# A change to a kernel

A Trainium2 kernel in raw Bass. Each change is traced through the code before it is run; then its result is given, and at the end why.

## The inputs

From the reference program:

~~~python
D_MODEL = 1024
BATCH = 1
SEQ = 512
DEPTH = 2
N_A_LAYERS = DEPTH // 2
N_B_LAYERS = DEPTH - N_A_LAYERS
EPS = 1e-6
A_HEADS = 8
A_DK = 128
A_DV = 256
A_QK_W = A_HEADS * A_DK
A_V_W = A_HEADS * A_DV
A_CONV_CH = 2 * A_QK_W + A_V_W
A_IN_W = A_CONV_CH + A_V_W + 2 * A_HEADS
CONV_W = 4
CHUNK = 64
B_Q_HEADS = 32
B_KV_HEADS = 4
B_GROUP = B_Q_HEADS // B_KV_HEADS
B_HD = 64
B_W = B_Q_HEADS * B_HD
B_KV_W = B_KV_HEADS * B_HD
WINDOW = 128
BLOCK = 128
N_BUCKETS = 32
MAX_DIST = 128
N_MIXERS = 2
POOL_WINDOWS = (2, 4, 8, 16)
N_POOL_GROUPS = len(POOL_WINDOWS)
POOL_GROUP_DIM = D_MODEL // N_POOL_GROUPS
CONV_KERNEL = 31
D_FF = ((8 * D_MODEL // 3 + 255) // 256) * 256
RMS_EPS = 1e-6
LN_EPS = 1e-5
FFN_RESIDUAL_WEIGHT = 0.5
N_POOL_LAYERS = len(range(0, DEPTH, N_MIXERS))
N_CONV_LAYERS = len(range(1, DEPTH, N_MIXERS))
_drawn_inputs = setup_inputs
def setup_inputs(seed=0):
    out = dict(first_inputs(seed))
    for name, value in second_inputs(seed + 1).items():
        if name != "x":
            out[name + "_2"] = value
    return out
def setup_inputs(seed=0):
    import zlib
    import numpy as np
    out = dict(_drawn_inputs(seed))
    spreads = {}
    factors = {'a_norm': 2.756,
     'a_o_gain': 4.891,
     'kv_norm': 8.0,
     'k_gain': 8.0,
     'b_norm': 8.0,
     'b_q_gain': 8.0,
     'b_sinks': 64.0,
     'pool_b_2': 200.0,
     'conv_b_pw1_2': 200.0,
     'conv_b_dw_2': 200.0,
     'conv_ln_b_2': 200.0,
     'conv_b_pw2_2': 200.0,
     'norm_g_2': 8.0,
     'ffn_w_in_2': 4.272,
     'ffn_w_out_2': 4.262,
     'pool_w_2': 2.956,
     'pool_scale_2': 32.184,
     'conv_w_pw1_2': 35.339,
     'conv_w_dw_2': 35.662,
     'conv_ln_g_2': 64.0,
     'conv_w_pw2_2': 26.998}
    for name, (base, spread) in spreads.items():
        noise = np.random.default_rng([zlib.crc32(name.encode()), seed]).standard_normal(out[name].shape)
        drawn = base * np.exp(spread * noise) if base else spread * noise
        out[name] = __import__('jax').numpy.asarray(drawn.astype(out[name].dtype))
    for name, factor in factors.items():
        out[name] = (out[name] * factor).astype(out[name].dtype)
    return out
~~~

## The kernel

This version passes the check below. Parts that the changes do not touch are left out, as marked.

~~~python
import math
from contextlib import ExitStack
import numpy as np
import concourse.bass as bass
from concourse import mybir
F32 = mybir.dt.float32
F32R = mybir.dt.float32r
ACT = mybir.ActivationFunctionType
ALU = mybir.AluOpType
P = 128
D = 1024
T = 512
KC = D // P
TC = T // P
A_HEADS, A_DK, A_DV, TAPS = 8, 128, 256, 4
A_QK_W, A_V_W = A_HEADS * A_DK, A_HEADS * A_DV
A_Z0 = 2 * A_QK_W + A_V_W
A_AB0 = A_Z0 + A_V_W
A_PAIRS = A_HEADS // 2
B_HEADS, B_KV, B_HD = 32, 4, 64
B_W, B_KV_W = B_HEADS * B_HD, B_KV * B_HD
WINDOW = 128
BUCKETS, MAX_DIST = 32, 128
FF = 2816
# ... lines 25 to 31 stand in the diff
TILE = 2048
MASKED = -1e30
EPS, LN_EPS = 1e-6, 1e-5
A_BODY = "IIIIIIOO"
A_TILES = "IIII" + A_BODY * (A_PAIRS - 1) + "IIOO"
B_STEPS = B_HEADS // 4
B_TILES = "II" + "IIO" * (B_STEPS - 1) + "O"
FF_TILES = "II" + "IIO" * (FF_STEPS - 1) + "O"
TILES = A_TILES + "II" + B_TILES
# ... lines 41 to 50 left out
T_PW1 = len(TILES)
TILES += "I" * 8
T_PW2 = len(TILES)
# ... lines 54 to 57 left out
CHUNK_CREDIT, SPLIT_CREDIT, IN_CREDIT, OUT_CREDIT = 1, 2, 4, 8
def chunks_before(t):
    return sum(CHUNKS[k] for k in TILES[:t])
def in_before(t):
    return 2 * TILES[:t].count("I")
# ... lines 63 to 66 left out
def at(f, t, i, period):
    return f(t) if i is None else i * (f(t + period) - f(t)) + f(t)
class Marks:
    def __init__(self, sem, names):
        self.sem, self.names = sem, names
        self.n, self.pos, self.next = len(names), {x: k for k, x in enumerate(names)}, 0
# ... lines 73 to 83 left out
    def before(self, eng, name, i=0):
# ... lines 85 to 93 left out
PARAMS = {}
# ... lines 95 to 100 left out
        PARAMS[name] = row
# ... lines 102 to 105 left out
        PARAMS[name] = row
        row += n
_place()
def build(nc, x, a_norm, a_w_in, a_conv, a_A_log, a_dt_bias, a_o_gain, a_w_out, kv_norm, w_kv,
# ... lines 110 to 113 left out
    with ctx:
        def sb(name, shape, dt=F32, into=ctx):
            return into.enter_context(nc.sbuf_tensor(name, shape, dt))
        def sem(name):
            return ctx.enter_context(nc.semaphore(name))
# ... lines 119 to 126 left out
        cols = sb("cols", [P, 5 * P])
        ident = sb("ident", [P, P])
        ones = sb("ones", [P, P])
# ... lines 130 to 134 left out
        block_mask = sb("block_mask", [P, LEVELS + 1, BK])
        eps = sb("eps", [P, 4])
# ... lines 137 to 147 left out
        with ExitStack() as s:
            n_sq = sb("n_sq", [P, 2, T], into=s)
            n_sum = sb("n_sum", [P, T], into=s)
            n_rb = sb("n_rb", [P, T], into=s)
            n_rstd = sb("n_rstd", [P, T], into=s)
            n_h = sb("n_h", [P, 2, T], into=s)
        with ExitStack() as s:
            sb("below_setup", [P, NORM_COLS], into=s)
            param_rows = sb("param_rows", [P, 5, P], into=s)
            x_tok = sb("x_tok", [P, TC, D], into=s)
# ... lines 158 to 179 left out
        binv_T, binv = b_wide[:, 0, 0:8 * BK], b_wide[:, 0, 8 * BK:16 * BK]
        bprod = b_wide[:, 1, 0:8 * BK]
        hinv, hprod = masked[:, 0, 0:16 * BK], masked[:, 1, 0:16 * BK]
# ... lines 183 to 205 left out
            f_hid = sb("f_hid", [P, 2, T], into=s)
            pool_g = sb("pool_g", [P, 4, TC, 256], into=s)
            pool_bs = sb("pool_bs", [P, KC], into=s)
            sb("above_b", [P, B_COLS - 4 * T - 4 * TC * 256 - KC], into=s)
            band = sb("band", [P, 4, TC, P + 2 * POOL_PAD], into=s)
        with ExitStack() as s:
            sb("below_d", [P, NORM_COLS], into=s)
# ... lines 213 to 224 stand in the diff
        rel_scratch = nc.dram_tensor("rel_scratch", [B_HEADS, 3 * P], F32, kind="Internal").ap()
        rel_band = bass.AP(tensor=rel_scratch.tensor, offset=0, ap=[[3 * P, B_HEADS], [1, P], [1, 2 * P]])
        gate_scratch = nc.dram_tensor("gate_scratch", [2, A_HEADS, T], F32, kind="Internal").ap()
        gate_rows = [bass.AP(tensor=gate_scratch.tensor, offset=u * A_HEADS * T, ap=[[T, A_HEADS], [0, P], [1, T]])
                     for u in range(2)]
        ps = ctx.enter_context(nc.psum_tensor("ps", [P, 8, T], F32))
        raw_loaded = [sem("raw_loaded0"), sem("raw_loaded1")]
# ... lines 232 to 234 left out
        in_free = sem("in_free")
# ... lines 236 to 239 left out
        sq_ready, sum_ready, stat_ready = sem("sq_ready"), sem("sum_ready"), sem("stat_ready")
        root_ready, inv_ready, wide_ready, bcast_ready, rstd_ready = (
            sem("root_ready"), sem("inv_ready"), sem("wide_ready"), sem("bcast_ready"), sem("rstd_ready"))
        hf_ready, h_hi_ready, h_ready = sem("hf_ready"), sem("h_hi_ready"), sem("h_ready")
        x_loaded, rows_clear, rows_loaded, small_loaded = (
            sem("x_loaded"), sem("rows_clear"), sem("rows_loaded"), sem("small_loaded"))
        cols_ready, x_ready = sem("cols_ready"), sem("x_ready")
        setup_pe, rel_ready, rel_stored = sem("setup_pe"), sem("rel_ready"), sem("rel_stored")
        rel_chain = sem("rel_chain")
        gate_stored, gate_loaded = sem("gate_stored"), sem("gate_loaded")
        SMALL = 16 * 5
# ... lines 251 to 259 stand in the diff
        out_stored, y_ready, y_pe = sem("out_stored"), sem("y_ready"), sem("y_pe")
        def col(name, k):
            c = PARAMS[name] + k
            return cols[:, c:c + 1]
        def cols256(w, c):
            return w[:, c].rearrange("(k p) n -> p k n", p=P)
        def rows256(w, r):
            return w[r, :].rearrange("(k p) n -> p k n", p=P)
        def load(sp, t, src, i=None, period=0):
            sp.wait_ge(lo_done, at(lambda u: u - 2 + SPLIT_CREDIT + 1, t, i, period))
            n = 1024 if len(src.shape) == 3 and src.shape[1] == 2 else 256
            dst = w_raw[:, t % 2].rearrange("p (k n) -> p k n", n=n)
            sp.dma_start(dst, src).then_inc(raw_loaded[t % 2], 16)
        def round_tile(act, t, i=None, period=0):
            act.wait_ge(raw_loaded[t % 2], at(lambda u: 16 * (u // 2 + 1), t, i, period))
            if t >= 2 or i is not None:
                act.wait_ge(chunk_done, at(lambda u: chunks_before(u - 1) + CHUNK_CREDIT, t, i, period))
            nc.scalar.activation(w_hi[:, t % 2], w_raw[:, t % 2], ACT.Copy).then_inc(hi_done, 1)
        def split_tile(dve, t, i=None, period=0):
            dve.wait_ge(hi_done, at(lambda u: u + 1, t, i, period))
            nc.vector.tensor_tensor(w_lo[:, t % 2], w_raw[:, t % 2], w_hi[:, t % 2].bitcast(F32),
                                    ALU.subtract).then_inc(lo_done, 1)
        def arriving(pe, h_from, wh, wl, banks):
            for k in range(KC):
                pe.wait_ge(h_ready, h_from + k + 1)
                for c in range(2):
                    w, dst = slice(k * 256 + c * P, k * 256 + c * P + P), ps[:, banks[c]]
                    nc.tensor.matmul(dst, wh[:, w], h_hi[:, k], start=k == 0, stop=False)
                    nc.tensor.matmul(dst, wh[:, w], h_lo[:, k], start=False, stop=False)
                    ins = nc.tensor.matmul(dst, wl[:, w], h_hi[:, k], start=False, stop=k == KC - 1)
                    if k == KC - 1:
                        ins.then_inc(chunk_done, 1)
        def products(dst, terms):
            for k, (wh, wl, xh, xl) in enumerate(terms):
                last = k == len(terms) - 1
                nc.tensor.matmul(dst, wh, xh, start=(k == 0), stop=False)
                nc.tensor.matmul(dst, wh, xl, start=False, stop=False)
                m = nc.tensor.matmul(dst, wl, xh, start=False, stop=last)
            return m
        def pe_tile(pe, t, i=None, period=0, h_from=None, all_free=False, between=None):
            kind, slot = TILES[t], t % 2
            pe.wait_ge(lo_done, at(lambda u: u + 1 + SPLIT_CREDIT, t, i, period))
            wh, wl = w_hi[:, slot], w_lo[:, slot]
            if kind == "I":
                bank = 2 * ((in_before(t) // 2) % 2)
                pe.wait_ge(in_free, at(in_before, t, i, period) + (IN_CREDIT if all_free else IN_CREDIT - 2))
                if h_from is not None:
                    arriving(pe, h_from, wh, wl, (bank, bank + 1))
                    return
                for c in range(2):
                    terms = []
                    for k in range(KC):
                        w = slice(k * 256 + c * P, k * 256 + c * P + P)
                        terms.append((wh[:, w], wl[:, w], h_hi[:, k], h_lo[:, k]))
                    products(ps[:, bank + c], terms).then_inc(chunk_done, 1)
                    if c == 0 and between is not None:
                        between()
            else:
                pe.wait_ge(pair_ready, at(lambda u: pairs_before(u) + 1, t, i, period))
                buf = pairs_before(t) % 2
                for n in range(8):
                    pe.wait_ge(out_free, at(out_before, t, i, period) + (n - 4 + OUT_CREDIT + 1))
                    terms = []
                    for k in range(2):
                        w = slice(k * D + n * P, k * D + n * P + P)
                        terms.append((wh[:, w], wl[:, w], a_hi[:, buf, k], a_lo[:, buf, k]))
                    products(ps[:, 4 + n % 4], terms).then_inc(chunk_done, 1)
        def add_chunks(dve, t, ns, i=None, period=0, scale=1.0, bias=None, stat=None):
            for n in ns:
                dve.wait_ge(chunk_done, at(chunks_before, t, i, period) + (n + 1 + CHUNK_CREDIT))
                src = ps[:, 4 + n % 4]
                if bias is not None:
                    ins = nc.vector.scalar_tensor_tensor(xT[:, n], src, col(bias, n), xT[:, n], ALU.add, ALU.add)
                else:
                    ins = nc.vector.scalar_tensor_tensor(xT[:, n], src, scale, xT[:, n], ALU.mult, ALU.add)
                ins.then_inc(out_free, 1)
                if stat is not None and n >= 2:
                    dve_sum(dve, stat, n - 1)
        def wait_chunk(eng, t, c, i=None, period=0):
            eng.wait_ge(chunk_done, at(chunks_before, t, i, period) + (c + 1 + CHUNK_CREDIT))
        def out_added(eng, t, n):
            eng.wait_ge(out_free, out_before(t) + n + 1 + OUT_CREDIT)
        def in_all_free(eng, t, i=None, period=0):
            eng.wait_ge(in_free, at(in_before, t, i, period) + IN_CREDIT)
        def out_all_free(eng, t, i=None, period=0):
            eng.wait_ge(out_free, at(out_before, t, i, period) + OUT_CREDIT)
        def act_squares(act, m, ready, src=None):
            for n in range(KC):
                ready(act, n)
                if n >= 2:
                    act.wait_ge(sum_ready, 7 * m + n - 1)
                elif m and n == 1:
                    act.wait_ge(stat_ready, m)
                elif m:
                    act.wait_ge(sum_ready, 7 * m)
                nc.scalar.activation(n_sq[:, n % 2], (xT if src is None else src)[:, n], ACT.Square).then_inc(sq_ready, 1)
        def pe_sums(pe, m, t, bank=6):
            out_all_free(pe, t)
            pe.wait_ge(total_ready, m + 1 if m < LN_STAT else m)
            for c in range(TC):
                ins = nc.tensor.matmul(ps[:, bank, c:c + 1], n_sum[:, c * P:c * P + P], ones[:, 0:1], start=True, stop=True)
            ins.then_inc(stat_ready, 1)
        def pe_stat(pe, m, t):
            pe_sums(pe, m, t)
            pe_spread(pe, m)
        def pe_spread(pe, m):
            pe.wait_ge(wide_ready, SPREAD.index(m) + 1)
            for c in range(TC):
                ins = nc.tensor.matmul(ps[:, 7, c * P:c * P + P], n_rb[:, c * P:c * P + P], ident[:],
                                       start=True, stop=True)
            ins.then_inc(bcast_ready, 1)
        def act_root(act, m, e=0, bank=6):
# ... lines 372 to 378 stand in the diff
            dve.wait_ge(sq_ready, 8 * m + n + 1)
            if n > 1:
                dve.wait_ge(sum_ready, 7 * m + n)
# ... lines 382 to 388 stand in the diff
        def dve_widen(dve, m):
            dve_inverse(dve, m)
            dve.wait_ge(inv_ready, m + 1)
            nc.vector.tensor_copy(n_rb[:].rearrange("p (c q) -> p c q", q=P),
                                  tok[:, 4:8].rearrange("p (c o) -> p c o", o=1).to_broadcast([P, TC, P])
                                  ).then_inc(wide_ready, 1)
        def dve_copied(dve, m):
            dve.wait_ge(bcast_ready, SPREAD.index(m) + 1)
# ... lines 397 to 406 stand in the diff
            if meanwhile is not None:
                meanwhile(dve)
            if copied:
                dve_copied(dve, m)
            else:
                dve.wait_ge(bcast_ready, SPREAD.index(m) + 1)
        def dve_h(dve, m, q, gain, prev_tile=None):
            rstd = n_rstd[:] if m in COPIED else ps[:, 7]
            if prev_tile is not None:
                wait_chunk(dve, prev_tile, 1)
            for n in range(KC + 1):
# ... lines 418 to 422 left out
                if n >= 1:
                    dve.wait_ge(h_hi_ready, 8 * q + n)
                    nc.vector.tensor_tensor(h_lo[:, n - 1], n_h[:, (n - 1) % 2],
                                            h_hi[:, n - 1].bitcast(F32), ALU.subtract).then_inc(h_ready, 1)
        def act_h(act, q, after={}):
            for n in range(KC):
                act.wait_ge(hf_ready, 8 * SCALED.index(q) + n + 1)
                nc.scalar.activation(h_hi[:, n], n_h[:, n % 2], ACT.Copy).then_inc(h_hi_ready, 1)
                if n in after:
                    after[n]()
        def act_gained(act, m, q, t, gain, last=None):
            for n in range(KC):
                out_added(act, t, n)
                nc.scalar.activation(h_hi[:, n], xT[:, n], ACT.Copy, scale=col(*gain(n))).then_inc(h_hi_ready, 1)
                if n == KC - 1 and last is not None:
                    round_tile(act, last)
                if n >= 2:
                    act.wait_ge(sum_ready, 7 * m + n - 1)
                else:
                    act.wait_ge(stat_ready, m)
                nc.scalar.activation(n_sq[:, n % 2], xT[:, n], ACT.Square).then_inc(sq_ready, 1)
        def dve_gained(dve, q, gain, add):
            for n in range(KC + 1):
                if n < KC:
                    add(n)
                if n >= 1:
                    dve.wait_ge(h_hi_ready, 8 * q + n)
                    nc.vector.scalar_tensor_tensor(h_lo[:, n - 1], xT[:, n - 1], col(*gain(n - 1)),
                                                   h_hi[:, n - 1].bitcast(F32), ALU.mult, ALU.subtract
                                                   ).then_inc(h_ready, 1)
        def gp_sums(pool, m):
            pool.wait_ge(stat_ready, m)
            for n in range(1, KC):
                pool.wait_ge(sq_ready, 8 * m + n + 1)
                if n > 1:
                    pool.wait_ge(sum_ready, 7 * m + n)
                ins = nc.gpsimd.tensor_tensor(n_sum[:], n_sq[:, 0] if n == 1 else n_sum[:], n_sq[:, n % 2], ALU.add)
                if n < KC - 1:
                    ins.then_inc(sum_ready, 2 if n == 1 else 1)
                else:
                    ins.then_inc(total_ready, 1)
        NA = len(A_BODY)
        heads = (0, 1)
        lv = range(1, LEVELS)
        ROWS = [slice(BK * n, BK * n + BK) for n in range(4)]
# ... lines 468 to 597 left out
        def pe_filler(pe, tiles, i=None, period=0, h_from=None):
            def parts():
                for u in tiles:
                    pe.wait_ge(lo_done, at(lambda w: w + 1 + SPLIT_CREDIT, u, i, period))
                    wh, wl = w_hi[:, u % 2], w_lo[:, u % 2]
                    if h_from is not None and u == tiles[0]:
                        pe.wait_ge(in_free, in_before(u) + IN_CREDIT)
# ... lines 605 to 608 left out
                    for c in range(2):
                        pe.wait_ge(in_free, at(in_before, u, i, period) + (c - 1 + IN_CREDIT))
                        for k in range(KC):
                            w, dst = slice(k * 256 + c * P, k * 256 + c * P + P), ps[:, c]
# ... lines 613 to 760 left out
        def act_take_q(act, c, i):
# ... lines 762 to 770 left out
            nc.scalar.activation(conv_in[:, c % 2, TAPS - 1:], ps[:, c % 2], ACT.Copy).then_inc(in_free, 1)
# ... lines 772 to 796 left out
        def act_a(act, i):
            fn = nc.scalar.activation
            last = last_pair(i)
            def take_z(c):
                t, r, period = a_tile_at(c // 2, i)
                wait_chunk(act, t, c % 2, r, period)
                fn(z_gate[:, c], ps[:, c % 2], ACT.Copy).then_inc(in_free, 1)
# ... lines 804 to 815 left out
            for c in (2, 3, 0, 1):
                a_pe.wait(act, f"ss{c}", i)
                e, scale = (1, 1.0 / A_DK) if c < 2 else (2, 1.0 / 64)
# ... lines 819 to 825 left out
            for a in heads:
                a_gp.wait(act, f"msk{a}", i)
                for c in range(TC):
                    ins = fn(decay[:, a, c * P:c * P + P], masked[:, a, c * P:c * P + P], ACT.Exp,
                             bias=gate["neg_cum"][:, c, bass.ds(i * 2 + a, 1)])
# ... lines 831 to 880 left out
            for a in heads:
                for d in range(2):
                    a_dve.wait(act, f"gt{a}{d}", i)
                    fn(a_hi[:, a, d], z_gate[:, 2 * a + d], ACT.Copy).then_inc(a_hi_ready, 1)
# ... lines 885 to 895 left out
        def dve_pair(dve, t, src, i=None, period=0):
            buf = pairs_before(t) % 2
            for d in range(2):
                dve.wait_ge(a_hi_ready, at(lambda u: 2 * pairs_before(u), t, i, period) + (d + 1))
                ins = nc.vector.tensor_tensor(a_lo[:, buf, d], src[:, d], a_hi[:, buf, d].bitcast(F32), ALU.subtract)
            ins.then_inc(pair_ready, 1)
        def dve_tap(dve, c, j, i, n=None):
            v = nc.vector
            if j == 0:
# ... lines 905 to 908 left out
                dve.wait_ge(in_free, at(in_before, t, r, period) + (2 + IN_CREDIT))
            w = (0, 8)[c == 2] if c < 4 else 16 + c - 4
            step = 2 if c < 4 else 4
            for u in range(2):
                src = conv_in[:, u, j:j + T]
                row = PARAMS["a_conv"] + j * 32 + w + u
                tap = cols[:, row:row + 1] if n is not None else cols[:, bass.ds(i * step + (row + step), 1)]
                dst = qkv[:, c + u]
# ... lines 917 to 939 left out
        def dve_a(dve, i):
# ... lines 941 to 954 left out
            for c in (2, 3, 0, 1):
                a_act.wait(dve, f"rs{c}", i)
                dst = qn[:, c] if c < 2 else qkv[:, c]
# ... lines 958 to 1129 left out
        def act_kv(act):
            fn = nc.scalar.activation
            round_tile(act, T_KV + 1)
            for c in range(4):
                wait_chunk(act, T_KV + c // 2, c % 2)
                fn(kvf[:, c], ps[:, c], ACT.Copy).then_inc(in_free, 1)
                if c < 2:
                    act.wait_ge(in_free, in_before(T_KV) + c + 1 + IN_CREDIT)
# ... lines 1138 to 1201 left out
        def pe_b(pe, j, pp):
# ... lines 1203 to 1206 left out
            def scores(b):
# ... lines 1208 to 1213 left out
                else:
                    b_dve.wait(pe, f"add{b - 1}{pp}", j)
# ... lines 1216 to 1272 left out
        def act_q_take(act, c, t, i, j, pp):
            wait_chunk(act, t, c, i, NB)
            q_act.done(f"sq{c}{pp}", nc.scalar.activation(q_sq[:, c], ps[:, c], ACT.Square))
            nc.scalar.activation(q_cur[:, 1 - pp, c], ps[:, c], ACT.Copy).then_inc(in_free, 1)
        def act_z_take(act, c, t, i, pp):
            wait_chunk(act, t, c, i, NB)
            nc.scalar.activation(zb_gate[:, 1 - pp, c], ps[:, c], ACT.Silu).then_inc(in_free, 1)
# ... lines 1280 to 1286 left out
        def act_b(act, j, pp):
# ... lines 1288 to 1324 left out
            for c in range(2):
                b_dve.wait(act, f"gt{c}{pp}", j)
                fn(a_hi[:, pp, c], zb_gate[:, pp, c], ACT.Copy).then_inc(a_hi_ready, 1)
# ... lines 1328 to 1416 left out
        def ff_silu(act, t, c, i=None):
            act.wait_ge(in_free, at(in_before, t, i, 6) + (c + 1 + IN_CREDIT))
            nc.scalar.activation(f_gate[:, c], f_gate[:, c], ACT.Silu).then_inc(f_silu, 1)
        def gp_gated(pool, f, s, i=None):
            for c in range(2):
                pool.wait_ge(f_silu, f_count(f, s, c, i))
                nc.gpsimd.tensor_tensor(f_gate[:, c], f_gate[:, c], n_rstd[:], ALU.mult).then_inc(f_gated, 1)
# ... lines 1424 to 1428 left out
        def ff_round(act, f, t, i=None):
            for c in range(2):
                act.wait_ge(in_free, at(in_before, t, i, 6) + (c + 3 + IN_CREDIT))
                buf = a_buf(f, t)
                nc.scalar.activation(a_hi[:, buf, c], f_hid[:, c], ACT.Copy).then_inc(a_hi_ready, 1)
# ... lines 1434 to 1457 left out
        def ff_scale(dve, t, c, i=None):
            wait_chunk(dve, t, c, i, 6)
            nc.vector.tensor_tensor(f_gate[:, c], ps[:, c], n_rstd[:], ALU.mult).then_inc(in_free, 1)
        def ff_product(dve, f, t, s, i=None):
            n = pairs_before(a_tile(f, t))
            dve.wait_ge(pair_ready, n if i is None else i * 2 + n)
            for c in range(2):
                wait_chunk(dve, t + 1, c, i, 6)
                dve.wait_ge(f_gated, f_count(f, s, c, i))
                nc.vector.tensor_tensor(f_hid[:, c], f_gate[:, c], ps[:, 2 + c], ALU.mult).then_inc(in_free, 1)
        def ff_pair(dve, f, t, i=None):
            u = a_tile(f, t)
            base, buf = pairs_before(u), pairs_before(u) % 2
            for d in range(2):
                n = 2 * base + d + 1
                dve.wait_ge(a_hi_ready, n if i is None else i * 4 + n)
# ... lines 1474 to 1512 left out
        def gp_pool_consts(pool):
# ... lines 1514 to 1521 left out
            for g in range(4):
# ... lines 1523 to 1535 left out
                step(pool.affine_select(out=band[:, g], in_=band[:, g], compare_op=ALU.is_ge, fill=0.0,
                                        base=half - POOL_PAD - 1, pattern=[[0, TC], [1, width_]],
# ... lines 1538 to 1544 left out
        def pe_pool(pe, q):
            mm = nc.tensor.matmul
            wh, wl = w_hi[:, T_POOL % 2], w_lo[:, T_POOL % 2]
            def by_matrix(g):
# ... lines 1549 to 1551 left out
                for c in range(TC):
# ... lines 1553 to 1557 left out
                    ins = products(ps[:, POOL_BANK[g] + c // 2, (c % 2) * 256:(c % 2) * 256 + 256], terms)
                ins.then_inc(pool_g_made, 1)
            def pooled(g):
                pe.wait_ge(pool_g_out, (1, 3, 3, 4)[g])
                for n in (2 * g, 2 * g + 1):
                    pe.wait_ge(out_free, out_before(T_POOL) + (n - 4 + OUT_CREDIT + 1))
                    dst = ps[:, 4 + n % 4]
                    src = lambda c: pool_g[:, g, c, (n % 2) * P:(n % 2) * P + P]
                    for c in range(TC):
                        mm(dst[:, c * P:c * P + P], src(c), band[:, g, c, POOL_PAD:POOL_PAD + P],
                           start=c == 0, stop=False)
                    for c in range(TC):
                        if c:
                            ins = mm(dst[:, c * P - POOL_PAD:c * P], src(c), band[:, g, c, 0:POOL_PAD],
                               start=False, stop=c == TC - 1)
                        if c < TC - 1:
                            mm(dst[:, c * P + P:c * P + P + POOL_PAD], src(c), band[:, g, c, POOL_PAD + P:],
# ... lines 1575 to 1582 left out
            pe_sums(pe, POOL_STAT, T_POOL, bank=4)
# ... lines 1584 to 1589 left out
        def act_pool_out(act, g):
            act.wait_ge(pool_g_made, g + 1)
            act.wait_ge(inv_ready, POOL_STAT + 1)
            for c in range(TC):
                b = POOL_BANK[g] + c // 2
                ins = nc.scalar.activation(pool_g[:, g, c], ps[:, b, (c % 2) * 256:(c % 2) * 256 + 256],
                                           ACT.Copy, scale=tok[:, 4 + c:5 + c])
            ins.then_inc(pool_g_out, 1)
        def act_pool(act, q):
            act_root(act, POOL_STAT, bank=4)
            for g in range(4):
                act_pool_out(act, g)
                for n in (2 * g, 2 * g + 1):
                    act.wait_ge(pool_step, 1)
                    act.wait_ge(h_ready, 8 * q + n + 1)
                    nc.scalar.activation(xT[:, n], xT[:, n], ACT.Identity, bias=pool_bs[:, n:n + 1]).then_inc(pool_biased, 1)
        def dve_pool(dve, q, gain):
            v = nc.vector
            b, c = PARAMS["pool_b"], PARAMS["pool_scale"]
            v.tensor_tensor(pool_bs[:], cols[:, b:b + KC], cols[:, c:c + KC], ALU.mult).then_inc(pool_step, 1)
            dve_inverse(dve, POOL_STAT)
            split_tile(dve, T_POOL + 1)
            def add(n):
                wait_chunk(dve, T_POOL, n)
                dve.wait_ge(pool_biased, n + 1)
                v.scalar_tensor_tensor(xT[:, n], ps[:, 4 + n % 4], col("pool_scale", n), xT[:, n], ALU.mult,
                                       ALU.add).then_inc(out_free, 1)
            dve_gained(dve, q, gain, add)
        NC = 2
        glu_act = sem("glu_act")
# ... lines 1620 to 1671 stand in the diff
            round_tile(act, t + 2, i, NC)
            for c in range(2):
                wait_chunk(act, t + 1, c, i, NC)
                act.wait_ge(in_free, at(in_before, t, i, NC) + (2 * c - 2 + IN_CREDIT))
# ... lines 1676 to 1696 stand in the diff
                                                          scale=col("ln_g", n)))
            def rounded(n):
                ln_act.wait(act, f"s{n}")
                buf = pairs_before(T_PW2 + n // 2) % 2
                nc.scalar.activation(a_hi[:, buf, n % 2], dw_y[:, n], ACT.Copy).then_inc(a_hi_ready, 1)
            for n in (0, 1):
                silu(n)
                rounded(n)
            round_tile(act, T_PW2 + 1)
# ... lines 1706 to 1710 left out
            for s in (2, 3):
                wait_chunk(act, T_PW2 + s - 2, 7)
                rounded(2 * s)
                rounded(2 * s + 1)
                round_tile(act, T_PW2 + s)
            round_tile(act, T_PW2 + 4)
        def dve_glu(dve, base, i=None):
            v, t = nc.vector, T_PW1 + base
            for c in range(2):
                n = base + c
                wait_chunk(dve, t, c, i, NC)
                dve.wait_ge(glu_act, n + 1 if i is None else i * 2 + (n + 1))
                g = glu[:, n:n + 1] if i is None else glu[:, bass.ds(i * 2 + n, 1)]
                bias = col("pw1_b", n) if i is None else cols[:, bass.ds(i * 2 + (PARAMS["pw1_b"] + n), 1)]
                src = ps[:, c:c + 1, :]
                v.scalar_tensor_tensor(g[:, :, DW_PAD:DW_PAD + T], src, bias, glu_s[:, c:c + 1], ALU.add,
# ... lines 1727 to 1735 stand in the diff
                return cols[:, r + KC - 2:r + KC - 1] if i is None else cols[:, bass.ds(i * 2 + r, 1)]
            before = KC // 2 - 1
            for j in range(PE_TAPS, DW):
                if t is not None and j == (PE_TAPS + DW) // 2:
                    split_tile(dve, t + 1, i, NC)
                for c in range(2):
                    n = KC - 2 + c
                    y = dw_y[:, n:n + 1] if i is None else dw_y[:, bass.ds(i * 2 + c, 1)]
                    src = (glu[:, n:n + 1] if i is None else glu[:, bass.ds(i * 2 + c, 1)])[:, :, j:j + T]
                    tap = pc(PARAMS["dw"] + j * KC + c)
                    if j == PE_TAPS:
                        ins = v.tensor_scalar(y, src, tap, pc(PARAMS["dw_b"] + c), ALU.mult, ALU.add)
                    else:
                        done = 2 * (j - PE_TAPS) + c - 1
                        dve.wait_ge(dw_step, before * DW_STEPS + done if i is None else i * DW_STEPS + done)
                        ins = v.scalar_tensor_tensor(y, src, tap, y, ALU.mult, ALU.add)
                    ins.then_inc(dw_step, 1)
        def dve_taps_add(dve, i=None):
            for c in range(2):
                y = dw_y[:, KC - 2 + c:KC - 1 + c] if i is None else dw_y[:, bass.ds(i * 2 + c, 1)]
                done = DW_STEPS - 1 + c
                before = KC // 2 - 1
                dve.wait_ge(dw_step, before * DW_STEPS + done if i is None else i * DW_STEPS + done)
                dve.wait_ge(taps_done, KC + c + 1 if i is None else i * 2 + (c + 3))
# ... lines 1760 to 1768 stand in the diff
            split_tile(dve, T_PW1 + 1)
            split_tile(dve, T_PW1 + 2)
# ... lines 1771 to 1784 stand in the diff
                scaled(n)
            dve_pair(dve, T_PW2, dw_y[:, 0:2])
            split_tile(dve, T_PW2 + 1)
            scaled(4)
            scaled(5)
            dve_pair(dve, T_PW2 + 1, dw_y[:, 2:4])
            scaled(6)
            scaled(7)
            for s in range(3):
                add_chunks(dve, T_PW2 + s, range(0 if s == 0 else 2, 8))
                if s < 2:
                    add_chunks(dve, T_PW2 + s + 1, range(0, 2))
                    dve_pair(dve, T_PW2 + s + 2, dw_y[:, 2 * s + 4:2 * s + 6])
                    split_tile(dve, T_PW2 + s + 2)
            split_tile(dve, T_FF[3])
            dve_gained(dve, 8, gain_of("norm_g", 5 * KC), lambda n: add_chunks(dve, T_PW2 + 3, (n,), bias="pw2_b"))
# ... lines 1801 to 1805 left out
        def over_partitions(v, n):
            return bass.AP(tensor=v.tensor, offset=v.offset, ap=[[0, P], [1, n]])
        def act_loads(act):
            ld = lambda dst, src: act.dma_start(dst, src).then_inc(small_loaded, 16)
# ... lines 1810 to 1816 left out
        def load_rows(eng, half):
            n = 0
            for name, v, rows in (
# ... lines 1820 to 1833 left out
                r, b = PARAMS[name] % P, PARAMS[name] // P
# ... lines 1835 to 1840 left out
            dw = dw_w[0].rearrange("k (c p) -> (k c) p", p=P)
            eng.dma_start(param_rows[:, 1], dw[0:P]).then_inc(rows_loaded, 16)
            eng.dma_start(param_rows[0:DW_ROWS - P, 2], dw[P:DW_ROWS]).then_inc(rows_loaded, 16)
            for name, v in (("k_gain", k_gain.rearrange("(o d) -> o d", o=1)), ("q_gain", b_q_gain)):
                r = PARAMS[name] % P
# ... lines 1846 to 1938 left out
        def act_setup(act):
            act.sem_inc(in_free, IN_CREDIT)
        wab_round, wab_ready = sem("wab_round"), sem("wab_ready")
        def dve_setup(dve):
# ... lines 1943 to 1951 left out
            v.tensor_copy(cols[:], ps[:, 0:2].rearrange("p k t -> p (k t)")[:, 0:5 * P]).then_inc(cols_ready, 1)
        def dve_first_tile(dve):
            dve.wait_ge(wab_round, 1)
            nc.vector.tensor_tensor(wab_lo[:], wab_raw[:], wab_hi[:].bitcast(F32), ALU.subtract).then_inc(wab_ready, 1)
# ... lines 1956 to 1978 left out
        def act_output(act):
            for q in range(0, TC, 2):
                act.wait_ge(y_pe, q + 1)
                nc.scalar.activation(y_tok[:, q], ps[:, 2 * q:2 * q + 2].rearrange("p k t -> p (k t)"),
                                     ACT.Copy).then_inc(y_act, 1)
# ... lines 1984 to 2064 left out
        def _(pool):
# ... lines 2066 to 2073 left out
            def bias_load(j, pp):
                b_dve.before(pool, f"add3{pp}", j)
                pool.dma_start(bias_cur[:, pp], rel_band[bass.ds(j * 8 + 4 * pp, 4)].rearrange("h q s -> q h s")
# ... lines 2077 to 2085 left out
            gp_sums(pool, POOL_STAT)
# ... lines 2087 to 2094 left out
        def _(act):
# ... lines 2096 to 2099 left out
            nc.scalar.activation(wab_hi[:], wab_raw[:], ACT.Copy).then_inc(wab_round, 1)
            round_tile(act, 0)
            act_root(act, 0)
# ... lines 2103 to 2111 left out
            act_root(act, 1)
# ... lines 2113 to 2118 left out
            for pp in range(2):
                act_b(act, B_KV - 1, pp)
            act_gained(act, 2, 3, T_B_END - 1, gain_of("norm_g", 0), last=T_FF[0] + 1)
            act_ff(act, 0, 2)
            act_gained(act, POOL_STAT, 4, end_of(0), gain_of("norm_g", KC), last=T_POOL + 1)
            act_pool(act, 4)
            act_gained(act, 4, 5, T_POOL, gain_of("norm_g", 2 * KC), last=T_FF[1] + 1)
# ... lines 2126 to 2131 stand in the diff
            ln_act.begin(act)
            act_conv(act, 7)
            act_gained(act, 8, 8, T_PW2 + 3, gain_of("norm_g", 5 * KC), last=T_FF[3] + 1)
            act_ff(act, 3, 8)
            act_squares(act, 9, added(end_of(3)))
            act_root(act, 9)
            act_output(act)
        @block.vector
        def _(dve):
            dve_setup(dve)
            dve_rstd(dve, 0, meanwhile=dve_first_tile)
# ... lines 2143 to 2155 left out
            dve_rstd(dve, 1, copied=True)
# ... lines 2157 to 2168 left out
            dve_rstd(dve, 6)
            dve_h(dve, 6, 7, gain_of("norm_g", 4 * KC))
            ln_dve.begin(dve)
            dve.sem_inc(taps_added, 2)
            dve_conv(dve, 7)
            dve_ff(dve, 3, 8, dve_ff_stat(dve, 9))
            dve_rstd(dve, 9, copied=True)
            dve_output(dve, 9)
        @block.tensor
        def _(pe):
# ... lines 2179 to 2203 left out
            pe.sem_inc(taps_done, 2)
# ... lines 2205 to 2227 left out
~~~

## The check

Each version is built for the chip and then run in the instruction-level simulator with its race detector on. The run must end, and the outputs must be finite and agree with the reference within bounds. A version can fail by a data race, a semaphore race, a deadlock, NaN or inf, wrong values, a read of memory that it has not written, or a refusal by the build. The simulator fills memory that was never written with NaN and refuses most reads of bytes that still belong to an earlier tile. The race detector takes semaphore waits and drains, with what follows from them, as order. Queue order serves between TensorE's matmuls and transposes, except in the row-tile case below; on another engine it does not order a compute instruction's write after an earlier compute instruction's read, whatever the distance. It also counts as data races, when nothing orders them, two engines on one PSUM bank and 32-partition quadrant, reads included; two matmuls from different row tiles of one tiling mode into one bank and quadrant; and two Pool instructions in which different Q7 cores both read or both write the same 16 partitions, the cores being counted from each operand's start partition. A wait on an engine's compute instruction covers its earlier compute instructions. Most reads of SBUF or PSUM bytes last written under another tensor's name are refused, padding included.

## Change 1, to the kernel above

~~~diff
--- before.py
+++ after.py
@@ -25,7 +25,9 @@
 FF_STEPS = FF // 256
 DW = 31
 DW_PAD = DW // 2
-PE_TAPS = 11
+SHIFTS = 4
+PE_STEPS = 5
+PE_TAPS = SHIFTS * PE_STEPS
 POOL_PAD = 8
 LEVELS = 5
 BK = 32
@@ -213,12 +215,9 @@
             glu = sb("glu", [P, KC, T + 2 * DW_PAD], into=s)
             glu_s = sb("glu_s", [P, 2, T], into=s)
             dw_y = sb("dw_y", [P, KC, T], into=s)
-            glu_hi = sb("glu_hi", [P, 2, T + 2 * DW_PAD], F32R, into=s)
-            glu_lo = sb("glu_lo", [P, 2, T + 2 * DW_PAD], F32R, into=s)
-            taps_hi = sb("taps_hi", [P, PE_TAPS, KC], F32R, into=s)
-            taps_lo = sb("taps_lo", [P, PE_TAPS, KC], F32R, into=s)
-            diag_hi = sb("diag_hi", [P, 2, PE_TAPS, P], F32R, into=s)
-            diag_lo = sb("diag_lo", [P, 2, PE_TAPS, P], F32R, into=s)
+            shifted = sb("shifted", [P, 2, 4, T + PE_TAPS - SHIFTS], into=s)
+            taps_x = sb("taps_x", [P, 4, PE_STEPS, KC], into=s)
+            tap_blocks = sb("tap_blocks", [P, 2, 4 * PE_STEPS, BK], into=s)
         with ExitStack() as s:
             sb("below_out", [P, NORM_COLS], into=s)
             y_tok = sb("y_tok", [P, TC, D], into=s)
@@ -251,9 +250,10 @@
         FIRST_TILE = {1: T_KV, 6: T_PW1}
         LN_STAT = 7
         POOL_STAT = 3
-        COPIED = (1, 2, 4, 5, 7, 8, 9)
+        COPIED = (1, 2, 4, 5, 8, 9)
+        ROOTED = [m for m in range(10) if m != LN_STAT]
         SCALED = (0, 1, 2, 7)
-        SPREAD = [m for m in range(10) if m != POOL_STAT]
+        SPREAD = [m for m in range(10) if m not in (POOL_STAT, LN_STAT)]
         junk_ready = sem("junk_ready")
         total_ready = sem("total_ready")
         bias_loaded = [sem("bias_loaded0"), sem("bias_loaded1")]
@@ -372,7 +372,7 @@
             nc.scalar.activation(table_junk[:], eps[:, 0:1], ACT.Sqrt).then_inc(junk_ready, 1)
             act.wait_ge(stat_ready, m + 1)
             if m:
-                act.wait_ge(inv_ready, m)
+                act.wait_ge(inv_ready, ROOTED.index(m))
             nc.scalar.activation(tok[:, 0:4], ps[:, bank, 0:4], ACT.Sqrt, bias=eps[:, e:e + 1],
                                  scale=1.0 / D).then_inc(root_ready, 1)
         def dve_sum(dve, m, n):
@@ -382,7 +382,7 @@
             nc.vector.tensor_tensor(n_sum[:], n_sq[:, 0] if n == 1 else n_sum[:], n_sq[:, n % 2],
                                     ALU.add).then_inc(sum_ready, 2 if n == 1 else 1)
         def dve_inverse(dve, m):
-            dve.wait_ge(root_ready, m + 1)
+            dve.wait_ge(root_ready, ROOTED.index(m) + 1)
             if m:
                 dve.wait_ge(wide_ready, len([k for k in SPREAD if k < m]))
             nc.vector.reciprocal(tok[:, 4:8], tok[:, 0:4]).then_inc(inv_ready, 1)
@@ -397,10 +397,9 @@
             nc.vector.tensor_copy(n_rstd[:], ps[:, 7]).then_inc(rstd_ready, 1)
             dve.wait_ge(rstd_ready, COPIED.index(m) + 1)
         def dve_rstd(dve, m, copied=False, meanwhile=None):
-            if m != LN_STAT:
-                dve.wait_ge(sq_ready, 8 * m + 8)
-                dve.wait_ge(sum_ready, 7 * m + 7)
-                nc.vector.tensor_tensor(n_sum[:], n_sum[:], n_sq[:, (KC - 1) % 2], ALU.add).then_inc(total_ready, 1)
+            dve.wait_ge(sq_ready, 8 * m + 8)
+            dve.wait_ge(sum_ready, 7 * m + 7)
+            nc.vector.tensor_tensor(n_sum[:], n_sum[:], n_sq[:, (KC - 1) % 2], ALU.add).then_inc(total_ready, 1)
             if m in FIRST_TILE:
                 split_tile(dve, FIRST_TILE[m])
             dve_widen(dve, m)
@@ -1620,52 +1619,70 @@
         glu_pad = sem("glu_pad")
         dw_step = sem("dw_step")
         taps_done, diag_ready = sem("taps_done"), sem("diag_ready")
-        glu_hi_done, glu_lo_done, taps_split = sem("glu_hi_done"), sem("glu_lo_done"), sem("taps_split")
         taps_added = sem("taps_added")
+        taps_moved, ln_logs, ln_rstd = sem("taps_moved"), sem("ln_logs"), sem("ln_rstd")
+        glu_moved = [sem("glu_moved0"), sem("glu_moved1")]
         DW_STEPS = 2 * (DW - PE_TAPS)
-        tap_rows = cols[:, PARAMS["dw"]:PARAMS["dw"] + PE_TAPS * KC]
+        GLU_MOVES = 16 * 4 * SHIFTS
         ln_pe = Marks(sem("ln_pe"), ["sum"])
         ln_dve = Marks(sem("ln_dve"), [f"c{n}" for n in range(KC)] + [f"n{n}" for n in range(KC)])
         ln_act = Marks(sem("ln_act"), [f"s{n}" for n in range(KC)])
         def pe_taps(pe, i=None):
-            pe.wait_ge(glu_lo_done, KC // 2 if i is None else i + 1)
             pe.wait_ge(taps_added, KC if i is None else i * 2 + 2)
             for c in range(2):
-                pe.wait_ge(diag_ready, 4 * (KC // 2) - 2 + 2 * c if i is None else i * 4 + (2 + 2 * c))
-                products(ps[:, 4 + c], [(diag_hi[:, c, j], diag_lo[:, c, j], glu_hi[:, c, j:j + T],
-                                         glu_lo[:, c, j:j + T]) for j in range(PE_TAPS)]).then_inc(taps_done, 1)
+                pe.wait_ge(diag_ready, KC - 1 + c if i is None else i * 2 + (1 + c))
+                pe.wait_ge(glu_moved[c], KC // 2 * GLU_MOVES if i is None else i * GLU_MOVES + GLU_MOVES)
+                for j in range(PE_STEPS):
+                    for g, r in enumerate(ROWS):
+                        ins = nc.tensor.matmul(ps[r, 4 + c], tap_blocks[:, c, g * PE_STEPS + j],
+                                               shifted[:, c, g, j * SHIFTS:j * SHIFTS + T], start=j == 0, stop=j == PE_STEPS - 1)
+                ins.then_inc(taps_done, 1)
         def pe_conv(pe, m, q):
             for k in range(NC):
                 pe_tile(pe, T_PW1 + k, h_from=8 * q if k == 0 else None)
             with pe.Fori(0, KC // 2 - 1) as i:
-                for k in range(NC):
-                    pe_tile(pe, T_PW1 + NC + k, i, NC, all_free=k == 0)
+                t = T_PW1 + NC
+                pe_tile(pe, t, i, NC, between=lambda: pe.wait_ge(in_free, at(in_before, t, i, NC) + IN_CREDIT))
                 pe_taps(pe, i)
-            pe_taps(pe)
+                pe_tile(pe, t + 1, i, NC)
             in_all_free(pe, T_PW2)
             for n in range(KC):
-                if n in (0, KC - 2):
-                    pe.wait_ge(taps_added, KC if n == 0 else KC + 2)
+                if n == 0:
+                    pe.wait_ge(taps_added, KC)
+                elif n == KC - 2:
+                    pe_taps(pe)
+                    pe.wait_ge(taps_added, KC + 2)
                 ins = nc.tensor.matmul(ps[:, 0], ones[:], dw_y[:, n], start=n == 0, stop=n == KC - 1)
             ln_pe.done("sum", ins)
             for n in range(KC):
                 pe.wait_ge(sq_ready, 8 * m + n + 1)
-                for c in range(TC):
-                    ins = nc.tensor.matmul(ps[:, 6, c:c + 1], n_sq[:, n % 2, c * P:c * P + P], ones[:, 0:1],
-                                           start=n == 0 and c == 0, stop=n == KC - 1 and c == TC - 1)
-                ins.then_inc(sum_ready if n < KC - 1 else stat_ready, 1)
-            pe_spread(pe, m)
+                nc.tensor.matmul(ps[:, 6], ones[:], n_sq[:, n % 2], start=n == 0, stop=n == KC - 1
+                                 ).then_inc(sum_ready if n < KC - 1 else stat_ready, 1)
             for s in range(4):
                 pe_tile(pe, T_PW2 + s)
         def gp_taps(pool):
-            pool.wait_ge(taps_split, 2)
+            pool.wait_ge(taps_moved, 16 * 4 * SHIFTS)
             with pool.Fori(0, KC // 2) as i:
                 for c in range(2):
                     pool.wait_ge(taps_done, i * 2 + (1 + c))
-                    for dst, src in ((diag_hi, taps_hi), (diag_lo, taps_lo)):
-                        tap = src[:, :, bass.ds(i * 2 + c, 1)].bitcast(F32).to_broadcast([P, PE_TAPS, P])
-                        nc.gpsimd.tensor_tensor(dst[:, c], ident[:].rearrange("p (o q) -> p o q", o=1)
-                                                .to_broadcast([P, PE_TAPS, P]), tap, ALU.mult).then_inc(diag_ready, 1)
+                    tap = (taps_x[:, :, :, bass.ds(i * 2 + c, 1)].rearrange("p g j o -> p (g j) o")
+                           .to_broadcast([P, 4 * PE_STEPS, BK]))
+                    nc.gpsimd.tensor_tensor(tap_blocks[:, c], block_mask[:, LEVELS:LEVELS + 1].to_broadcast([P, 4 * PE_STEPS, BK]),
+                                            tap, ALU.mult).then_inc(diag_ready, 1)
+        def act_taps(act):
+            tap_rows = cols[:, PARAMS["dw"]:PARAMS["dw"] + PE_TAPS * KC].rearrange("p (j u n) -> p u j n", u=SHIFTS, n=KC)
+            for u, to in enumerate(ROWS):
+                for g, r in enumerate(ROWS):
+                    act.dma_start(taps_x[to, g], tap_rows[r, u]).then_inc(taps_moved, 16)
+        def act_shifted(act, base, c, i=None):
+            n = base + c
+            act.wait_ge(in_free, at(in_before, T_PW1 + base, i, NC) + (2 * c + 2 + IN_CREDIT))
+            act.wait_ge(taps_done, n + 1 if i is None else i * 2 + (n + 1))
+            for u, to in enumerate(ROWS):
+                for g, r in enumerate(ROWS):
+                    src = glu[r, n:n + 1] if i is None else glu[r, bass.ds(i * 2 + n, 1)]
+                    act.dma_start(shifted[to, c, g], src[:, :, u:u + T + PE_TAPS - SHIFTS].rearrange("p o t -> p (o t)")
+                                  ).then_inc(glu_moved[c], 16)
         def act_glu(act, base, i=None):
             t = T_PW1 + base
             round_tile(act, t + 1, i, NC)
@@ -1676,21 +1693,16 @@
                 bias = (col("pw1_b", KC + base + c) if i is None
                         else cols[:, bass.ds(i * 2 + (PARAMS["pw1_b"] + KC + base + c), 1)])
                 nc.scalar.activation(glu_s[:, c], ps[:, 2 + c], ACT.Sigmoid, bias=bias).then_inc(glu_act, 1)
-        def act_glu_hi(act, i=None):
-            act.wait_ge(in_free, in_before(T_PW2) + IN_CREDIT if i is None
-                        else at(in_before, T_PW1 + NC, i, NC) + IN_CREDIT)
-            act.wait_ge(taps_done, KC if i is None else i * 2 + 2)
-            g = glu[:, KC - 2:KC] if i is None else glu[:, bass.ds(i * 2, 2)]
-            nc.scalar.activation(glu_hi[:], g, ACT.Copy).then_inc(glu_hi_done, 1)
+                act_shifted(act, base, c, i)
         def act_conv(act, m):
-            nc.scalar.activation(taps_hi[:].rearrange("p j n -> p (j n)"), tap_rows, ACT.Copy).then_inc(glu_hi_done, 1)
             act_glu(act, 0)
             with act.Fori(0, KC // 2 - 1) as i:
-                act_glu_hi(act, i)
                 act_glu(act, NC, i)
-            act_glu_hi(act)
             act_squares(act, m, lambda e, n: ln_dve.wait(e, f"c{n}"), dw_y)
-            act_root(act, m, 3)
+            act.wait_ge(stat_ready, m + 1)
+            nc.scalar.activation(n_rb[:], ps[:, 6], ACT.Ln, bias=eps[:, 3:4], scale=1.0 / D).then_inc(ln_logs, 1)
+            act.wait_ge(ln_logs, 1)
+            nc.scalar.activation(n_rstd[:], n_rb[:], ACT.Exp, scale=-0.5).then_inc(ln_rstd, 1)
             def silu(n):
                 ln_dve.wait(act, f"n{n}")
                 ln_act.done(f"s{n}", nc.scalar.activation(dw_y[:, n], dw_y[:, n], ACT.Silu, bias=col("ln_b", n),
@@ -1727,9 +1739,6 @@
                                        ALU.mult).then_inc(in_free, 2)
         def dve_taps(dve, i=None, t=None):
             v = nc.vector
-            dve.wait_ge(glu_hi_done, KC // 2 + 1 if i is None else i + 2)
-            g = glu[:, KC - 2:KC] if i is None else glu[:, bass.ds(i * 2, 2)]
-            v.tensor_tensor(glu_lo[:], g, glu_hi[:].bitcast(F32), ALU.subtract).then_inc(glu_lo_done, 1)
             if t is not None:
                 split_tile(dve, t, i, NC)
             def pc(r):
@@ -1760,9 +1769,6 @@
                 nc.vector.tensor_tensor(y, y, ps[:, 4 + c:5 + c, :], ALU.add).then_inc(taps_added, 1)
         def dve_conv(dve, m):
             v = nc.vector
-            dve.wait_ge(glu_hi_done, 1)
-            v.tensor_tensor(taps_lo[:].rearrange("p j n -> p (j n)"), tap_rows, taps_hi[:].rearrange("p j n -> p (j n)").bitcast(F32),
-                            ALU.subtract).then_inc(taps_split, 2)
             v.memset(glu[:, :, 0:DW_PAD], 0.0).then_inc(glu_pad, 1)
             v.memset(glu[:, :, DW_PAD + T:], 0.0).then_inc(glu_pad, 1)
             dve.wait_ge(glu_pad, 2)
@@ -1771,14 +1777,14 @@
             dve_glu(dve, 0)
             with dve.Fori(0, KC // 2 - 1) as i:
                 dve_taps(dve, i, T_PW1 + NC + 1)
+                dve_taps_add(dve, i)
                 dve_glu(dve, NC, i)
-                dve_taps_add(dve, i)
             dve_taps(dve)
             dve_taps_add(dve)
             ln_pe.wait(dve, "sum")
             for n in range(KC):
                 ln_dve.done(f"c{n}", v.scalar_tensor_tensor(dw_y[:, n], ps[:, 0], -1.0 / D, dw_y[:, n], ALU.mult, ALU.add))
-            dve_rstd(dve, m, copied=True)
+            dve.wait_ge(ln_rstd, 1)
             def scaled(n):
                 ln_dve.done(f"n{n}", v.tensor_tensor(dw_y[:, n], dw_y[:, n], n_rstd[:], ALU.mult))
             for n in range(4):
@@ -2126,6 +2132,7 @@
             act_ff(act, 1, 4)
             act_gained(act, 5, 6, end_of(1), gain_of("norm_g", 3 * KC), last=T_FF[2] + 1)
             act_ff(act, 2, 5)
+            act_taps(act)
             act_squares(act, 6, added(end_of(2)))
             act_root(act, 6)
             act_h(act, 7)
~~~

### Trace

1. Hunks in order.
- Constants: PE_TAPS goes from 11 to 20 (SHIFTS 4, PE_STEPS 5).
- Buffers: `glu_hi/lo`, `taps_hi/lo`, `diag_hi/lo` go; `shifted`, `taps_x`, `tap_blocks` come.
- Lists: COPIED and SPREAD lose 7; ROOTED is new.
- `act_root`, `dve_inverse`: waits on `inv_ready` and `root_ready` now use ROOTED positions.
- `dve_rstd`: its LN_STAT exception goes.
- Conv block: new `pe_taps`, loop order, LN sum into bank 6, `gp_taps`, `act_taps`, `act_shifted`, Ln/Exp in `act_conv`; new semaphores `taps_moved`, `glu_moved`, `ln_logs`, `ln_rstd`.
- DVE: glu splitting goes; `dve_taps_add` precedes `dve_glu`; `dve_rstd(dve, m, copied=True)` becomes `dve.wait_ge(ln_rstd, 1)`.
- ACT block: `act_taps(act)` before `act_squares(act, 6, ...)`.

2. Space. The old conv tensors took 1084·2 + 88·2 + 2816·2 = 7976 words; the new ones 4224 + 160 + 1280 = 5664. The scope shrinks, so nothing overflows from this.

3. Does the tap arithmetic hold? `shifted[32u+q, c, g, t]` = glu[32g+q, n, u+t], width 512+16 = 528. The last read is j=4: 16 to 528, inside. The DMA source columns end before 3+528 = 531, below 542, and the pads are memset by DVE before its `in_free` increments. `taps_x[to, g]` takes `tap_rows[r, u]`, which is [32, 5, 8] with tap 4j+u, matching step j and row block u. `block_mask[:, LEVELS]` must be a stacked 32-wide identity; its fill is left out. DVE keeps taps 20 to 30, and DW_STEPS = 22. The merge "p g j o -> p (g j) o" is regular, since the g step of 40 equals 5·8. The sum over 128 contraction rows therefore gives four taps per matmul.

4. Is the matmul legal? lhsT is [128, 32], rhs [128, 512], the output 32 partitions of bank 4+c starting at 0, 32, 64 or 96. The Trainium skill says the output's start partition is the column tile, and that `first_mm` clears one bank over the written quadrants. Each quadrant's start at j=0 therefore leaves the other three alone. All use the full row extent, so no pair comes from different row tiles.

5. Counters of the taps. `glu_moved[c]` gains 16 DMAs × 16 = 256 = GLU_MOVES per group; the tail waits for 4·256 = 1024. `taps_moved` reaches 256, as `gp_taps` asks. `diag_ready` gains one per c: trip i=0 waits 1, 2; trip i=1 waits 3, 4; the tail waits 7, 8. `taps_done` starts at 2; `act_shifted` for group 1 waits 3+c, which group 0's c-th chain reaches, so `shifted` is not overwritten under PE. `gp_taps` at i=1 waits 3, 4, likewise for `tap_blocks`. `taps_added` starts at 2; the tail wants 8 and then 10, and three loop trips and the tail supply them.

6. Could the reordered conv loop deadlock? Trip 0: PE runs T_PW1+2, with bank 0 free once group 0's first `in_free` step has come, and `between` waiting for both steps before bank 1. Then come the taps of group 0, whose `glu_moved` was issued in `act_glu(act, 0)`. Then T_PW1+3, split at the head of `dve_taps`. ACT rounds T_PW1+4 after the chunks of T_PW1+2, before the taps. DVE adds the taps and then does group 1's GLU, whose sigmoid needs T_PW1+3. No cycle appears. Trip 2 repeats this with shifted counts. In the tail, PE sums n=0..5, runs the taps, waits for 10, then sums 6 and 7.

7. LN statistic. PE accumulates `ones` × `n_sq` into bank 6 over eight n, with `sum_ready` up by 7 and `stat_ready` by 1, reaching 8 = m+1. ACT computes Ln(var + eps) into `n_rb`, waits `ln_logs`, then Exp with -0.5 into `n_rstd`; DVE waits `ln_rstd`. PE's earlier `n_rb` reads (m=6) are covered by `stat_ready`. Later writes to bank 6 by T_PW2 wait on `pair_ready`, which follows `ln_rstd`. This is consistent and finite.

8. `taps_x` is written early, while FF 2 may still be finishing. Its offset is 13680 words or more above the norm area, while `f_hid` and its neighbour lie within the first 4·T of the B scope as the `above_b` filler suggests. Some placement lines are left out; the printed ones show no overlap.

9. The removed m=7 root, inverse, widen and spread: which waits counted them? `root_ready` now rises for m = 0..6, 8, 9, and `dve_inverse` waits ROOTED.index(m)+1: for m=9 that is 9, matched. `act_root` waits `inv_ready` at ROOTED.index(m): for m=9 that is 8, matched by 0..6 and 8. `wide_ready` and `bcast_ready` go through SPREAD: m=9 has index 7, wait 8, matched. `rstd_ready` goes through COPIED: m=9 wants 6, matched. `total_ready` was already m for m > 7, since m=7 never raised it.

10. One more user of `inv_ready` remains, in `dve_widen`: `dve_inverse(dve, m)` then `dve.wait_ge(inv_ready, m + 1)`. Was it altered? The hunk at 382 ends with the reciprocal inside `dve_inverse`; `dve_widen` is printed outside the diff, so it still asks m + 1. With m=6 the count is 7 and the wait is 7, which holds. After conv, `inv_ready` is still 7, because DVE no longer calls `dve_rstd` for 7. If m=8 goes through `dve_widen` (`dve_ff`'s body is left out), its reciprocal makes 8 and the wait is for 9.

11. Is it certain even without m=8? The DVE block prints `dve_rstd(dve, 9, copied=True)`, and `dve_rstd` calls `dve_widen(dve, m)`. At m=9 the reciprocals so far are m=0..6, 8 and 9, nine increments, and the wait wants 10. The only printed increment is in `dve_inverse`, and the next `dve_inverse` would come after this very wait. DVE stops; `wide_ready` never rises for that m, so PE's `pe_spread` stops too, and the output is never made. The pool's m=3 wait, POOL_STAT + 1 = 4, is unaffected.

12. Weighing. Steps 3 to 8 show no race, illegal operand or unwritten read on the printed lines. The wait of step 10 falls one short on every schedule, after the conv layer, at m=8 or at the latest at m=9. The forecast is a hang on `inv_ready` in `dve_widen`.

Verdict before the run: it deadlocks (chance of passing: 3 in 100).

### Result

The version failed with a data race.

~~~text
RaceCondition: Single-core race (core 0)
READ(glu) without proper synchronization with prior op WRITE(glu) which is DVE instruction #1979, but this READ is only synchronized with DVE instructions through #1978.
Prior Instruction I-6462 : DVE TensorScalarPtr out=[dt.float32@glu_set:R[DVE_tmp_6460][[4336, 128], [1, 512]]] in=[dt.float32@ps_set+512:[[4096, 128], [1, 512]], dt.float32@cols_set:R[DVE_tmp_6467][[640, 128], [1, 1]], dt.float32@glu_s_set+512:[[1024, 128], [1, 512]]] op0=AluOpType.add reverse0=False op1=AluOpType.mult reverse1=False apply_transpose=False is_tensor_scalar_addr=False is_scalar_tensor_tensor=True is_tensor_tensor_scan=False negate_second_output=False  update:S[in_free]+=2
Current Instruction I-6472 : DVE TensorScalarPtr out=[dt.float32@dw_y_set+3584:[[4096, 128], [1, 512]]] in=[dt.float32@glu_set+3814:[[4336, 128], [1, 512]], dt.float32@cols_set+295:[[640, 128], [1, 1]], dt.float32@cols_set+495:[[640, 128], [1, 1]]] op0=AluOpType.mult reverse0=False op1=AluOpType.add reverse1=False apply_transpose=False is_tensor_scalar_addr=False is_scalar_tensor_tensor=False is_tensor_tensor_scan=False negate_second_output=False  update:S[dw_step]++1
~~~

## Trying a fix

DVE reads `glu` in the tail's `dve_taps(dve)` before its own write is known complete. Offset 3814 is 7·542 + 20: channel block n=7, tap 20; the writer is `dve_glu` with c=1, raising `in_free` by 2. The removed wait on `glu_hi_done` closed this: ACT had waited on `in_free` first. Loop trips stay covered by `split_tile`, whose round follows `act_shifted`'s `in_free` wait; the tail has no split, and block 6 is covered by the second sigmoid. A repair can wait for the group's four `in_free` steps before the first tap; the head of `dve_taps` serves loop and tail alike. Step 10's separate slip, `m + 1` in `dve_widen`, would hang afterwards, so it takes the ROOTED position too.

~~~diff
--- before.py
+++ after.py
@@ -389,5 +389,5 @@
         def dve_widen(dve, m):
             dve_inverse(dve, m)
-            dve.wait_ge(inv_ready, m + 1)
+            dve.wait_ge(inv_ready, ROOTED.index(m) + 1)
             nc.vector.tensor_copy(n_rb[:].rearrange("p (c q) -> p c q", q=P),
                                   tok[:, 4:8].rearrange("p (c o) -> p c o", o=1).to_broadcast([P, TC, P])
@@ -1740,4 +1740,8 @@
         def dve_taps(dve, i=None, t=None):
             v = nc.vector
+            if i is None:
+                in_all_free(dve, T_PW2)
+            else:
+                in_all_free(dve, T_PW1 + NC, i, NC)
             if t is not None:
                 split_tile(dve, t, i, NC)
~~~

Each group raises `in_free` by 4, so the new waits ask exactly for the group just written: `in_before(T_PW1 + NC)` plus 4 per trip, and `in_before(T_PW2)` in the tail. Both counts come from earlier DVE instructions, so no cycle arises. `inv_ready` then reaches 8 at m=8 and 9 at m=9, as `dve_widen` asks. The remaining risk is a left-out user of the old counts, or a fault after the tail that the race hid; a pass is likely. Chance of passing: 83 in 100.

The patched version passed the check.

The run confirms that the race is gone and nothing behind it fails; the patched version was not run on a chip. It cures the fault. Only the tail's c=0 tap now waits for a write that it does not read, so "before the first tap" is more than needed: c=1's would do. "Both counts come from earlier DVE instructions" is loose: ACT adds `IN_CREDIT` and steps of earlier layers; the group's own four are DVE's. The m=8 count rests on left-out lines; no run tested the `dve_widen` hunk alone.

## Why change 1 failed

The deciding rule is the checker's, and the Trainium skill's Vector page agrees: DVE order alone does not make a read after a write safe. Before the change, `act_glu_hi` waited on `in_free`, and DVE's wait on `glu_hi_done` passed that on. The new wait asks for the write itself. Chip harm is unclear: the c=0 tap stands between, and that page measured one intervening op to remove staleness, for other forms.

The trace in hindsight. Step 12's "no race" was wrong. No step set the write `v.scalar_tensor_tensor(g[:, :, DW_PAD:DW_PAD + T], ...)` against the `src` read in `dve_taps`. Step 1 noted "glu splitting goes" and did not list the wait that went with it; step 6 followed the new order only for deadlock.

Steps 10 and 11 count correctly: `inv_ready` reaches 9 at m=9 while `dve_widen` asks 10. That hang was not run, since the race is met earlier, in the conv layer. The patched version asks `ROOTED.index(m) + 1`, which is 9 there. The error was to rank a later hang first without finishing the conv's own hazards.

To carry over. When a change removes a cross-engine round trip, list each removed wait and check which accesses it also ordered, those within one engine among them. Trace a peeled tail call separately, since a wait taken only in the loop may protect the looped calls alone.
